# Two-layer trunk: delta-rule recurrence, latent attention, convolution, dense and expert FFN

A Trainium2 kernel in Tile, and a series of changes to it. Each change is traced through the code, then its result is given.

For each of two layers the kernel runs three mixers and then a feed-forward part, many of the matmuls taking fp32 operands split into a high and a low `F32R` half. Inside `mixers`, `drive` interleaves four Python generators, `thread_r`, `thread_m`, `thread_c` and `background`, from yield to yield, by a key of start plus turns times step. TensorE writes PSUM tiles under the bank tags `"mm"`, `"at"`, `"r0"`, `"r1"`, `"pt"` and `"cv"`, and VectorE and ScalarE read them out to SBUF, while GpSimd takes memsets and some elementwise work. SBUF tags are reused along the computation, as `"MT"` holds first `w2` and then the masked chunk matrices. The framework orders accesses by semaphores and hands a slot on after every accessor of its earlier tile has finished.

## The inputs

The reference program's inputs, by name, type and shape:

~~~text
x: float32 [1, 256, 1024]
c: float32 [1, 1024]
positions: int32 [1, 256]
ada_w: float32 [1024, 6144]
ada_b: float32 [6144]
ada_layer_bias: float32 [2, 6144]
norm1_g: float32 [2, 1024]
norm2_g: float32 [2, 1024]
w_in: float32 [2, 1024, 1952]
w_out: float32 [2, 1024, 1024]
conv_w: float32 [2, 31, 256]
conv_b: float32 [2, 256]
conv_ln_g: float32 [2, 256]
conv_ln_b: float32 [2, 256]
mla_q_norm_g: float32 [2, 256]
mla_w_uq: float32 [2, 256, 768]
mla_kv_norm_g: float32 [2, 128]
mla_w_ukv: float32 [2, 128, 1024]
qk_norm_q: float32 [2, 96]
qk_norm_k: float32 [2, 96]
rwkv_mu: float32 [2, 1024]
rwkv_w0: float32 [2, 256]
rwkv_w_up: float32 [2, 64, 256]
rwkv_a0: float32 [2, 256]
rwkv_a_up: float32 [2, 64, 256]
rwkv_g_up: float32 [2, 128, 256]
rwkv_k_k: float32 [2, 256]
rwkv_k_a: float32 [2, 256]
rwkv_r_k: float32 [2, 4, 64]
rwkv_ln_g: float32 [2, 256]
rwkv_ln_b: float32 [2, 256]
ffn_w_gate: float32 [1, 1024, 2816]
ffn_w_up: float32 [1, 1024, 2816]
ffn_w_down: float32 [1, 2816, 1024]
moe_router: float32 [1, 1024, 8]
moe_w_gate: float32 [1, 8, 1024, 3584]
moe_w_up: float32 [1, 8, 1024, 3584]
moe_w_down: float32 [1, 8, 3584, 1024]
~~~

## The kernel

This version passes the check below. Parts that the changes do not touch are left out, as marked.

~~~python
import math
from contextlib import ExitStack
import concourse.bass as bass
import concourse.tile as tile
from concourse import mybir
from concourse._compat import with_exitstack
F32 = mybir.dt.float32
F32R = mybir.dt.float32r
BF16 = mybir.dt.bfloat16
I32 = mybir.dt.int32
AF = mybir.ActivationFunctionType
OP = mybir.AluOpType
AX = mybir.AxisListType
PSUM = bass.MemoryType.PSUM
P = 128
T = 256
D = 1024
KD = 8
L = 2
NE = 8
FF = 2816
NFF = FF // 256
MFF = 3584
NG = MFF // 512
RMS_EPS = 1e-6
LN_EPS = 1e-5
GN_EPS = 64e-5
CK = 31
RING = 3
CONV_V = 13
DEPTH_H = 3
EXTRA = 5
ADA_P = 3
ADA_B = 2
WSPLIT = 2
SCHED = ((0, 1.0, 0), (6, 1.6, 0), (6, 2.0, 0), (0, 1.6, 0))
DEC = math.exp(-0.5)
MID = 63
_VEC = [("cw", 62), ("cb", 2), ("clg", 2), ("clb", 2),
        ("lb", 48), ("n1", 8), ("n2", 8), ("qn", 2), ("kvn", 1), ("gq", 1), ("gk", 1), ("gr", 64), ("mu", 8), ("a0", 2), ("kk", 2),
        ("ka", 2), ("rk", 2)]
VO, _o = {}, 0
# ... lines 43 to 45 left out
NV = _o
_CST = [("mA", 256), ("mcum", 129), ("lev", 160), ("id32", 32), ("hones", 2), ("ifr", 16)]
_CSM = [("iota", 128), ("mlo", 64), ("mhi", 64)]
# ... lines 49 to 52 left out
NC_ = _o
NCM = 256
RN = ("lo", "kT", "rT", "vT")
@with_exitstack
def trunk(ctx: ExitStack, tc: tile.TileContext, A, out, dbg=None, stop=None, soff=0):
    nc = tc.nc
    V, S, G, PE = nc.vector, nc.scalar, nc.gpsimd, nc.tensor
    cst = ctx.enter_context(tc.tile_pool(name="cst", bufs=1))
    big = ctx.enter_context(tc.tile_pool(name="big", bufs=1))
    spl = ctx.enter_context(tc.tile_pool(name="spl", bufs=3))
    sm = ctx.enter_context(tc.tile_pool(name="sm", bufs=2))
    dr = ctx.enter_context(tc.tile_pool(name="dr", bufs=1, space=bass.MemoryType.DRAM))
    ring = ctx.enter_context(tc.tile_pool(name="ring", bufs=RING))
    ps = ctx.enter_context(tc.tile_pool(name="ps", bufs=1, space=PSUM))
    PB = {"mm": 2, "at": 2, "r0": 1, "r1": 1, "pt": 1, "cv": 1}
    FREE4 = ("r0", "r1", "pt", "cv")
    rot = [0]
    def bank(tag, shape, name):
        if tag is None:
            tag = FREE4[rot[0] % 4]
            rot[0] += 1
        return ps.tile(shape, F32, tag=tag, name=name, bufs=PB[tag])
    def dump(name, ap):
        if dbg and name in dbg:
            nc.sync.dma_start(dbg[name], ap)
    extra = [None, 0]
    wcnt = [0]
    def wtile(src, n):
        i = wcnt[0] % (RING + extra[1])
        wcnt[0] += 1
        pool = ring if i < RING else extra[0]
        w = pool.tile([P, 2048], F32, tag="w", name="w", bufs=RING if i < RING else extra[1])
        nc.sync.dma_start(w[:, :n], src)
        return w
    def set_extra(pool, n):
        extra[0], extra[1] = pool, n
        wcnt[0] = 0
    def phase_pool(name):
        return tc.tile_pool(name=name, bufs=1, side="right", reuse_waits="tile")
    cB = big.tile([P, D], F32, tag="cB", name="cB")
    nc.sync.dma_start(cB, A["c"].to_broadcast([P, D]))
    x = big.tile([P, 2, D], F32, tag="x", name="x")
    idt = cst.tile([P, P], F32, name="idt")
    vec = cst.tile([P, L, NV], F32, name="vec")
    adab = cst.tile([P, 48], F32, name="adab")
    hold = []
    posi = cst.tile([P, 2], I32, name="posi")
    router = cst.tile([P, KD, NE], F32, name="router")
# ... lines 101 to 104 left out
    def load_consts():
        cs = big.tile([P, D], F32, tag="cs", name="cs")
        hold.append(cs)
        nc.sync.dma_start(cs[:, :NC_], A["cst"])
        cf = sm.tile([P, T], F32, tag="F", name="cf")
        nc.sync.dma_start(cf[:, :P], A["caus"])
        V.tensor_copy(causb, cf[:, :P])
        nc.sync.dma_start(posi, A["pos"])
        nc.sync.dma_start(router, A["router"])
    def C(n):
        o, w = CO[n]
        return hold[0][:, o:o + w]
    def vc(l, n, j=0, w=1):
        return vec[:, l, VO[n][0] + j:VO[n][0] + j + w]
    ident = idt
    mhalf = cst.tile([P, 32], F32, name="mhalf")
    G.memset(mhalf, -0.5)
    ones = cst.tile([P, P], F32, name="ones")
    G.memset(ones, 1.0)
    o256 = cst.tile([P, P], F32, name="o256")
    G.memset(o256, 1.0 / 256.0)
    identb = cst.tile([P, P], BF16, name="identb")
    V.tensor_copy(identb, ident)
    causb = cst.tile([P, P], BF16, name="causb")
    half = cst.tile([P, L, 6], F32, name="half")
    omu = cst.tile([P, L, 8], F32, name="omu")
    nkk = cst.tile([P, L, 2], F32, name="nkk")
    nka = cst.tile([P, L, 2], F32, name="nka")
    oka = cst.tile([P, L, 2], F32, name="oka")
    gq = cst.tile([P, L, 2], F32, name="gq")
# ... lines 135 to 143 left out
    def powmh(out_, in_, n):
        G.tensor_tensor(out_, in_, mhalf[:in_.shape[0], :n], OP.pow)
    cond = cst.tile([P, 48], F32, name="cond")
    mod = cst.tile([P, L, 48], F32, name="mod")
    bias = cst.tile([P, L, 48], F32, name="bias")
    g32 = cst.tile([P, L, 16], F32, name="g32")
# ... lines 150 to 154 left out
    silu = big.tile([P, D], F32, tag="gate", name="silu")
# ... lines 156 to 159 left out
    def cond_tile(w, j, every):
        acnt[0] += 1
        if every and acnt[0] % every == 0:
            for hf in range(2):
                c_ = slice(hf * 512, (hf + 1) * 512)
                G.tensor_tensor(w[:, c_], w[:, c_], cB[:, c_], OP.mult)
            S.activation(w, w, AF.Copy, accum_out=cond[:, j:j + 1])
        else:
            V.scalar_tensor_tensor(w, w, 1.0, cB, OP.mult, OP.mult, accum_out=cond[:, j:j + 1])
    def mods(l, a, b):
        V.tensor_tensor(mod[:, l, a:b], cond[:, a:b], bias[:, l, a:b], OP.add)
        for i, j in ((0, 8), (1, 32)):
            if a <= j < b:
                V.tensor_tensor(mod[:, l, j:j + 8], mod[:, l, j:j + 8], g32[:, l, 8 * i:8 * i + 8], OP.mult)
    def ada_rest(mx):
        for j in range(16, 48):
            w = mx.tile([P, D], F32, tag="adw", name="adw", bufs=ADA_B)
            nc.sync.dma_start(w, A["ada"][j])
            cond_tile(w, j, ADA_P)
            if j % 8 == 7:
                mods(0, j - 7, j + 1)
            yield
        mods(1, 0, 48)
    def gate_row(l, a, tag):
        t_ = big.tile([P, D], F32, tag=tag, name="g" + tag)
        for hf in range(2):
            pb = bank("cv", [P, 4, P], "pgate")
            for k in range(4):
                j = a + 4 * hf + k
                PE.matmul(pb[:, k], mod[:, l, j:j + 1].to_broadcast([P, P]), ident, start=True, stop=True)
            S.copy(t_[:, hf * 512:(hf + 1) * 512], pb.rearrange("p a b -> p (a b)"))
        return t_
    ang = cst.tile([P, 2, 16], F32, name="ang")
    cosT = cst.tile([P, 2, 16], F32, name="cosT")
    sinT = cst.tile([P, 2, 16], F32, name="sinT")
    def rope_tables():
        posf = cst.tile([P, 2], F32, name="posf")
# ... lines 197 to 199 left out
        n = cst.tile([P, 2, 16], F32, name="rn")
        ni = cst.tile([P, 2, 16], I32, name="rni")
        nh = cst.tile([P, 2, 16], F32, name="rnh")
# ... lines 203 to 220 left out
        PI = 3.1415925
# ... lines 222 to 226 left out
    def splitw(src, n=1024, shape=None, eng=None, pool=None):
        pool = pool or spl
        wh = pool.tile([P, 1024], F32R, tag="wh", name="wh", bufs=3)
        wl = pool.tile([P, 1024], F32R, tag="wl", name="wl", bufs=3)
        h = wh[:, :n]
        lo = wl[:, :n]
        if shape is not None:
            h = h.rearrange("p (a b) -> p a b", a=shape[0])
            lo = lo.rearrange("p (a b) -> p a b", a=shape[0])
        S.copy(h, src)
        (eng or V).tensor_tensor(lo, src, h.bitcast(F32), OP.subtract)
        return h, lo
    def mm3(o, aH, aL, bH, bL, start, stop):
        PE.matmul(o, aH, bH, start=start, stop=False)
        PE.matmul(o, aH, bL, start=False, stop=False)
        PE.matmul(o, aL, bH, start=False, stop=stop)
    def squares(xn, ss, t, hf):
        c_ = slice(hf * 512, (hf + 1) * 512)
        S.activation(xn[:, t, c_], x[:, t, c_], AF.Square, accum_out=ss[:, t, hf:hf + 1])
    def norm_front(xn, ss):
        rs = sm.tile([P, 2], F32, tag="rs", name="rs")
# ... lines 248 to 260 left out
    def modulate(out_, in_, l, a, k, act=False):
        g, sh = mod[:, l, a + 8 + k:a + 9 + k], mod[:, l, a + k:a + k + 1]
        if act or k % 2:
            S.activation(out_, in_, AF.Identity, scale=g, bias=sh)
        else:
            V.tensor_scalar(out_, in_, g, sh, OP.mult, OP.add)
    def norm_k(xT, l, a, k, hH, hL, act=False):
        F = sm.tile([P, T], F32, tag="F", name="F")
        modulate(F, xT[k // 2][:, k % 2], l, a, k, act)
        S.copy(hH[:, k], F)
        V.tensor_tensor(hL[:, k], F, hH[:, k].bitcast(F32), OP.subtract)
    def new_xn():
        return big.tile([P, 2, D], F32, tag="xn", name="xn"), sm.tile([P, 2, 2], F32, tag="ss", name="ss")
    def new_h():
        return (big.tile([P, KD, T], F32R, tag="hH", name="hH"), big.tile([P, KD, T], F32R, tag="hL", name="hL"))
    wsc = [0]
    def wsel():
        wsc[0] += 1
        return G if WSPLIT and wsc[0] % WSPLIT == 0 else V
    def proj256(w, hH, hL, name):
        w = w.rearrange("p (k c) -> p k c", k=KD)
        pu = bank("mm", [P, 2, T], name)
        for h in range(2):
            WH, WL = splitw(w[:, :, h * P:(h + 1) * P], 1024, (KD, P), wsel())
            for k in range(KD):
                mm3(pu[:, h], WH[:, k], WL[:, k], hH[:, k], hL[:, k], k == 0, k == KD - 1)
        return pu
    def rproj(l, xT, hH, hL, mx):
        puR = [bank(tg, [P, 2, T], "puR") for tg in ("mm", "mm", "at", "at")]
        wr = None
        if l == 0:
            w2 = mx.tile([P, 4, D], F32, tag="MT", name="w2")
        def stage(j):
# ... lines 294 to 297 left out
            elif i < 6:
                w = mx.tile([P, D], F32, tag="adw", name="adw", bufs=ADA_B)
            else:
                tg = ("smA", "cs")[i - 6]
                w = big.tile([P, D], F32, tag=tg, name=tg)
            nc.sync.dma_start(w, A["ada"][j])
            cond_tile(w, j, 0)
        for k in range(KD):
# ... lines 306 to 313 left out
            WH, WL = splitw(wr[:, (k % 2) * D:(k % 2 + 1) * D], eng=G if l == 0 else wsel())
# ... lines 315 to 323 left out
    def mixers(l, hH, hL, puR, mx):
        rr = [0]
        mA = C("mA").rearrange("p (f t) -> p f t", f=2)
        lev = C("lev").rearrange("p (l t) -> p l t", l=5)
        def rbank(shape, name):
            rr[0] += 1
            return bank(("r0", "r1")[rr[0] % 2], shape, name)
        def thread_r():
            smA = big.tile([P, D], F32, tag="smA", name="smA")
            nc.sync.dma_start(smA, A["smA"][l])
            lbB = mx.tile([P, T], F32, tag="lbB", name="lbB")
            nc.sync.dma_start(lbB, A["lnb"][l:l + 1].to_broadcast([P, T]))
            u = {}
            for nm, i, pu in zip(RN, (3, 1, 0, 2), puR):
                ut = mx.tile([P, 2, T], F32, tag=nm, name=nm)
                for h in range(2):
                    S.activation(ut[:, h], pu[:, h], AF.Copy, scale=omu[:, l, 2 * i + h:2 * i + h + 1])
                    V.scalar_tensor_tensor(ut[:, h, 1:], pu[:, h, :T - 1], vc(l, "mu", 2 * i + h), ut[:, h, 1:], OP.mult, OP.add)
                u[nm] = ut
                yield
            names = ("rT", "kT", "vT", "lo")
# ... lines 345 to 347 left out
            tw = mx.tile([P, T], F32, tag="tw", name="tw")
            G.memset(tw[64:65, :], 1.0)
            S.activation(tw[0:64], lo[0:64, 0], AF.Tanh)
            psW = rbank([P, 2, T], "psW")
            for c in range(2):
                PE.matmul(psW[:, c], tw[0:65, c * P:(c + 1) * P], smA[0:65, 0:256], start=True, stop=True)
            th1 = mx.tile([P, 2, T], F32, tag="th1", name="th1")
# ... lines 355 to 358 left out
            na = mx.tile([P, 2, T], F32, tag="na", name="na")
# ... lines 360 to 364 left out
            kkn = mx.tile([P, 2, T], F32, tag="kkn", name="kkn")
            sq = mx.tile([P, 2, T], F32, tag="sq", name="sq")
# ... lines 367 to 374 left out
            rs = mx.tile([P, 8], F32, tag="krs", name="krs")
            V.tensor_scalar(rs, psS[:, :8], 1e-24, None, OP.max)
            powmh(rs, rs, 8)
            rsx = mx.tile([P, 8, 64], F32, tag="rsx", name="rsx")
# ... lines 379 to 388 left out
            EE = mx.tile([P, 2, 2, 2, 129], F32, tag="EE", name="EE")
# ... lines 390 to 397 left out
            def c4(t_):
                return t_.rearrange("p j (c t) -> p j c t", c=2)
            yield
            AR = mx.tile([P, 2, 2, 2, P], F32, tag="AR", name="AR")
            yield
            bt = mx.tile([P, 2, T], F32, tag="bt", name="bt")
            kt = mx.tile([P, 2, T], F32, tag="kt", name="kt")
            kp = mx.tile([P, 2, T], F32, tag="rsx", name="kp")
# ... lines 406 to 414 left out
            Dd = mx.tile([P, 2], F32, tag="Dd", name="Dd")
# ... lines 416 to 418 left out
            vtok = mx.tile([P, 2, T], F32, tag="th1", name="vtok")
# ... lines 420 to 425 left out
            bktok = mx.tile([P, 2, T], F32, tag="vT", name="bktok")
            pb = rbank([P, 2, T], "pb")
            for i, src in enumerate((bt, kt)):
                for j in range(2):
                    PE.transpose(pb[:, i, j * P:(j + 1) * P], src[:, j, 0:P], ident)
            S.copy(bktok, pb)
            MT = mx.tile([P, 8, 4, P], F32, tag="MT", name="MT")
            G.memset(MT[64:128, :, :, 0:64], 0.0)
            Rf = mx.tile([P, 1032], F32, tag="EE", name="Rf")[:, :1024].rearrange("p (h t) -> p h t", h=8)
            G.memset(Rf, 0.0)
            T64 = mx.tile([P, 8, 64], F32, tag="kkn", name="T64")[0:64]
            G.memset(T64, 0.0)
            yt = mx.tile([P, 2, T], F32, tag="kT", name="yt")
            S0 = mx.tile([P, 2, 2, 64], F32, tag="S0", name="S0")
            G.memset(S0, 0.0)
            yield
            bon = mx.tile([P, 2, T], F32, tag="sq", name="bon")
            for j in range(2):
                V.scalar_tensor_tensor(bon[:, j], rT[:, j], vc(l, "rk", j), kp[:, j], OP.mult, OP.mult)
            psB = bank("cv", [P, 512], "psB")
            for c in range(2):
                for j in range(2):
                    o = (c * 2 + j) * 2
                    PE.matmul(psB[:, o:o + 2], bon[:, j, c * P:(c + 1) * P], C("hones"), start=True, stop=True)
            bsum = mx.tile([P, 8], F32, tag="bsum", name="bsum")
            S.copy(bsum, psB[:, :8])
            yield
            sg = mx.tile([P, T], F32, tag="tw", name="sg")
            S.activation(sg, lo[:, 1], AF.Tanh, scale=0.5)
            G.tensor_scalar(sg, sg, 0.5, 0.5, OP.mult, OP.add)
            psG = rbank([P, 2, T], "psG")
            for c in range(2):
                PE.matmul(psG[:, c], sg[:, c * P:(c + 1) * P], smA[:, 512:768], start=True, stop=True)
            gt = mx.tile([P, 2, T], F32, tag="lo", name="gt")
            S.copy(gt, psG)
            Pm = mx.tile([P, 2, T], F32, tag="na", name="Pm")
            Qm = mx.tile([P, 2, T], F32, tag="rT", name="Qm")
# ... lines 463 to 468 left out
            def h4(t_):
                return t_.rearrange("p (h i) -> p h i", h=4)
            for c in range(2):
                for h in range(4):
                    j, s = divmod(h, 2)
                    hc = c * 4 + h
                    r0 = 64 * s
                    pa = rbank([P, 4, P], "pA")
                    arhs = AR[r0:r0 + 64, j, c].rearrange("p a t -> p (a t)")
                    PE.matmul(pa[:, 0:2].rearrange("p a t -> p (a t)"), bt[r0:r0 + 64, j, c * P:(c + 1) * P], arhs, start=True, stop=True)
                    PE.matmul(pa[:, 2:4].rearrange("p a t -> p (a t)"), kt[r0:r0 + 64, j, c * P:(c + 1) * P], arhs, start=True, stop=True)
                    for a_, b_ in ((0, 0), (64, 64)):
                        V.tensor_tensor(MT[a_:a_ + 64, hc, :, b_:].rearrange("p (x y) t -> p x y t", x=2),
                                        pa[a_:a_ + 64, :, b_:].rearrange("p (x y) t -> p x y t", x=2),
                                        mA[a_:a_ + 64, :, b_:].unsqueeze(1).to_broadcast([64, 2, 2, P - b_]), OP.mult)
# ... lines 484 to 490 left out
            for c in range(2):
                NT = mx.tile([P, 4, 32], F32, tag=f"NT{c}", name="NT")
                for i in range(4):
                    (S.copy if i % 2 else V.tensor_copy)(NT[q32[i]], MT[q32[i], hss[c], 0, q32[i]])
                nl = mx.tile([P, 5, 4, 32], F32, tag=f"NTl{c}", name="NTl")
                V.tensor_tensor(nl, NT.unsqueeze(1).to_broadcast([P, 5, 4, 32]), lev.unsqueeze(2).to_broadcast([P, 5, 4, 32]), OP.mult)
                R = mx.tile([P, 4, 32], F32, tag=f"R{c}", name="R")
                t_ = mx.tile([P, 4, 32], F32, tag=f"T{c}", name="Tt")
# ... lines 499 to 503 left out
                Xx.append(mx.tile([P, 4, 64], F32, tag=f"X{c}", name="X")[:, :, 0:32])
# ... lines 505 to 523 left out
            for c in range(2):
                x2 = mx.tile([P, 4, 64], F32, tag=f"X{c}", name="X2")[:, :, 0:32]
# ... lines 526 to 536 left out
            for c in range(2):
# ... lines 538 to 543 left out
                for b in range(2):
                    S.copy(Rf[q32[2 * b], hss[c], q32[2 * b + 1]], pz[c][q32[2 * b], 1])
            yield
            pz = [bank(rt[c], [P, 2, 4, 64], "pz2") for c in range(2)]
            for c in range(2):
                for h in range(4):
                    PE.matmul(pz[c][64:128, 0, h], MT[0:64, c * 4 + h, 0, 64:128], T64[:, c * 4 + h], start=True, stop=True)
                x3 = mx.tile([P, 4, 64], F32, tag=f"X{c}", name="X3")
                X3.append(x3)
                S.copy(x3[64:128], pz[c][64:128, 0])
            for c in range(2):
                for h in range(4):
                    PE.matmul(pz[c][0:64, 1, h], X3[c][64:128, h], Rf[64:128, c * 4 + h, 64:128], start=True, stop=True)
                V.tensor_copy(Rf[0:64, hss[c], 64:128], pz[c][0:64, 1])
            yield
            WU = [mx.tile([P, 2, 4, 64], F32, tag=("bt", "kt")[c], name="WU") for c in range(2)]
            pwu = [bank(rt[c], [P, 2, 4, 64], "pwu") for c in range(2)]
            for c in range(2):
                for h in range(4):
                    PE.matmul(pwu[c][:, 0, h], MT[:, c * 4 + h, 2], vtok[:, c, h * 64:(h + 1) * 64],
                              start=(c == 0 or h == 0), stop=(c == 0))
                if c == 0:
                    V.tensor_copy(WU[0][:, 0], pwu[0][:, 0])
                    for h in range(4):
                        PE.matmul(pwu[0][:, 1, h], Rf[:, h], WU[0][:, 0, h], start=True, stop=True)
                    V.tensor_copy(WU[0][:, 1], pwu[0][:, 1])
            yield
            pS = bank("r0", [P, 2, 64], "pS")
            for h in range(4):
                j, s = divmod(h, 2)
                r = slice(64 * s, 64 * s + 64)
                PE.matmul(pS[r, j], bktok[:, 1, h * 64:(h + 1) * 64], vtok[:, 0, h * 64:(h + 1) * 64], start=True, stop=False)
                PE.matmul(pS[r, j], bktok[:, 0, h * 64:(h + 1) * 64], WU[0][:, 1, h], start=False, stop=True)
            for j in range(2):
                for s in range(2):
# ... lines 579 to 583 left out
            yield
            V.tensor_copy(WU[1][:, 0], pwu[1][:, 0])
            for h in range(4):
                PE.matmul(pwu[1][:, 1, h], Rf[:, 4 + h], WU[1][:, 0, h], start=True, stop=True)
            V.tensor_copy(WU[1][:, 1], pwu[1][:, 1])
            for c in range(2):
                py = bank(rt[c], [P, 4, 64], "py")
# ... lines 591 to 596 left out
                for h in range(4):
                    PE.matmul(py[:, h], MT[:, c * 4 + h, 1], WU[c][:, 1, h], start=False, stop=(h == 3))
                y4 = h4(yt[:, c])
                st = sm.tile([P, 8], F32, tag="st", name="st")
                V.tensor_reduce(st[:, 0:4], py, AX.X, OP.add)
                V.tensor_scalar(st[:, 0:4], st[:, 0:4], -1.0 / 64, None, OP.mult)
                V.tensor_tensor(y4, py, st[:, 0:4].unsqueeze(2).to_broadcast([P, 4, 64]), OP.add)
                ysq = mx.tile([P, 2, T], F32, tag="rsx", name="ysq")[:, 0].rearrange("p (h i) -> p h i", h=4)
                yield
                S.activation(ysq, y4, AF.Square)
                V.tensor_reduce(st[:, 4:8], ysq, AX.X, OP.add)
                V.tensor_scalar(st[:, 4:8], st[:, 4:8], 1.0 / 64, GN_EPS, OP.mult, OP.add)
                powmh(st[:, 4:8], st[:, 4:8], 4)
                V.tensor_tensor(y4, y4, st[:, 4:8].unsqueeze(2).to_broadcast([P, 4, 64]), OP.mult)
                V.tensor_tensor(yt[:, c], yt[:, c], Pm[:, c], OP.mult)
                V.tensor_tensor(yt[:, c], yt[:, c], Qm[:, c], OP.add)
                yield
            dump(f"yr{l}", yt)
            res["yt"] = yt
        def thread_m():
            wq = wtile(A["win"][l, 0], 2048)
# ... lines 618 to 620 left out
            cq = mx.tile([P, 3, T], F32, tag="cq", name="cq")
            csq = mx.tile([P, 2, 8, 96], F32, tag="q", name="csq").rearrange("p t h d -> p (t h d)")[:, :768].rearrange("p (a t) -> p a t", a=3)
# ... lines 623 to 626 left out
            rst = mx.tile([P, 4], F32, tag="rst", name="rst")
            pst = bank("pt", [P, 512], "pst")
            for t in range(2):
                for h in range(2):
# ... lines 631 to 633 left out
            yield
            w2 = wkv[:, :1280].rearrange("p (k c) -> p k c", k=KD)
            pu = bank("mm", [P, 2, T], "pukv")
            WH, WL = splitw(w2[:, :, 0:P], 1024, (KD, P))
            for k in range(KD):
                mm3(pu[:, 0], WH[:, k], WL[:, k], hH[:, k], hL[:, k], k == 0, k == KD - 1)
            WH, WL = splitw(w2[:, :, P:P + 32], 256, (KD, 32))
# ... lines 641 to 644 left out
            krT = sm.tile([P, T], F32, tag="F", name="krT")
            S.copy(krT[0:32], pu[0:32, 1])
            kr0 = mx.tile([P, 2, 32], F32, tag="kr0", name="kr0")
            pst = bank("pt", [P, 512], "pst")
            for t in range(2):
                PE.transpose(pst[:, 32 + 32 * t:64 + 32 * t], krT[0:32, t * P:(t + 1) * P], ident[0:32, 0:32])
            S.copy(kr0, pst[:, 32:96].rearrange("p (t d) -> p t d", t=2))
            for t in range(2):
# ... lines 653 to 655 left out
            yield
            krr = mx.tile([P, 2, 32], F32, tag="krr", name="krr")
            tb = mx.tile([P, 2, 2, 4, 16], F32, tag="tb", name="tb")
            for i in range(2):
                g1 = vc(l, "gr", 32 * i, 16).unsqueeze(1).to_broadcast([P, 2, 16])
                g2 = vc(l, "gr", 32 * i + 16, 16).unsqueeze(1).to_broadcast([P, 2, 16])
                G.tensor_tensor(tb[:, i, :, 0], cosT, g1, OP.mult)
                G.tensor_tensor(tb[:, i, :, 1], sinT, g2, OP.mult)
                G.tensor_tensor(tb[:, i, :, 2], sinT, g1, OP.mult)
                G.tensor_tensor(tb[:, i, :, 3], cosT, g2, OP.mult)
            r12 = mx.tile([P, 3, 8, 32], F32, tag="kf", name="r12")
            r1 = r12[:, 0]
            r2 = r12[:, 1]
            def rope(dst, src, tbl, shape, a, b):
                bc = lambda m: tbl[:, m].unsqueeze(1).to_broadcast([P, shape, 16])
                V.tensor_tensor(a[:, :, 0:16], src[:, :, 0:16], bc(0), OP.mult)
                V.tensor_tensor(b[:, :, 0:16], src[:, :, 16:32], bc(1), OP.mult)
                V.tensor_tensor(a[:, :, 16:32], src[:, :, 0:16], bc(2), OP.mult)
                V.tensor_tensor(b[:, :, 16:32], src[:, :, 16:32], bc(3), OP.mult)
                V.tensor_tensor(dst[:, :, 0:16], a[:, :, 0:16], b[:, :, 0:16], OP.subtract)
                V.tensor_tensor(dst[:, :, 16:32], a[:, :, 16:32], b[:, :, 16:32], OP.add)
# ... lines 677 to 679 left out
            q = mx.tile([P, 2, 8, 96], F32, tag="q", name="q")
            isc = 96.0 ** -0.5
            s8 = mx.tile([P, 2, 2, 8], F32, tag="s8", name="s8")
            kv = big.tile([P, 2, 8, P], F32, tag="xn", name="kv")
            for t in range(2):
                for hf in range(2):
                    pq = bank("at", [P, 512], "pq")
                    for k in range(2):
                        PE.matmul(pq[:, :384], cq[:, k, t * P:(t + 1) * P], smB[:, k * 768 + hf * 384:k * 768 + (hf + 1) * 384],
                                  start=(k == 0), stop=(k == 1))
                    S.activation(q[:, t, hf * 4:(hf + 1) * 4].rearrange("p h d -> p (h d)"), pq[:, :384], AF.Copy, scale=rst[:, t:t + 1])
                    pk = bank("at", [P, 512], "pk")
                    PE.matmul(pk, cq[:, 2, t * P:(t + 1) * P], smC[:, hf * 512:(hf + 1) * 512], start=True, stop=True)
                    S.activation(kv[:, t, hf * 4:(hf + 1) * 4].rearrange("p h d -> p (h d)"), pk, AF.Copy, scale=rst[:, 2 + t:3 + t])
                    yield
                j1 = mx.tile([P, 8, 96], F32, tag="ot", name="j1")
# ... lines 696 to 698 left out
                j2 = mx.tile([P, 8, 96], F32, tag="ot", name="j2")
                S.activation(j2[:, :, 0:64], kv[:, t, :, 0:64], AF.Square)
                S.activation(j2[:, :, 64:96], kr0[:, t].unsqueeze(1).to_broadcast([P, 8, 32]), AF.Square)
                V.tensor_reduce(s8[:, 1, t], j2, AX.X, OP.add)
                V.tensor_scalar(s8[:, :, t], s8[:, :, t], 1.0 / 96, RMS_EPS, OP.mult, OP.add)
                G.tensor_tensor(s8[:, :, t], s8[:, :, t], mhalf[:, 0:16].rearrange("p (a h) -> p a h", a=2), OP.pow)
                V.tensor_scalar(s8[:, 0, t], s8[:, 0, t], isc, None, OP.mult)
                yield
            ot = mx.tile([P, 2, 512], F32, tag="ot", name="ot")
            qk = {}
            def head_a(h):
                if h % 4 == 0:
                    kf = mx.tile([P, 2, 4, 96], F32, tag="kf", name="kf")
                    qk["kf"] = kf
                    for t in range(2):
                        r_ = s8[:, 1, t, h:h + 4]
                        V.tensor_tensor(kf[:, t, :, 0:64], kv[:, t, h:h + 4, 0:64], r_.unsqueeze(2).to_broadcast([P, 4, 64]), OP.mult)
                        V.tensor_tensor(kf[:, t, :, 64:96], krr[:, t:t + 1].to_broadcast([P, 4, 32]), r_.unsqueeze(2).to_broadcast([P, 4, 32]), OP.mult)
                qkT = mx.tile([96, 2, T], F32, tag="qkT", name="qkT", bufs=2)
                pt = bank("mm", [P, 2, T], "ptq")
                for i, (src, hh) in enumerate(((q, h), (qk["kf"], h % 4))):
                    for t in range(2):
                        PE.transpose(pt[:96, i, t * P:(t + 1) * P], src[:, t, hh], ident)
                S.activation(qkT[:, 0], pt[:96, 0], AF.Copy, scale=gq[:96, l, 0:1])
                (V.tensor_scalar(qkT[:, 1], pt[:96, 1], gq[:96, l, 1:2], None, OP.mult) if h % 2 else
                 S.activation(qkT[:, 1], pt[:96, 1], AF.Copy, scale=gq[:96, l, 1:2]))
                psc = bank("at", [P, 512], "psc")
                PE.matmul(psc[:, 0:128], qkT[:, 0, 0:P], qkT[:, 1, 0:P], start=True, stop=False)
                PE.matmul(psc[:, 0:128], identb, causb, start=False, stop=True)
                PE.matmul(psc[:, 128:384], qkT[:, 0, P:T], qkT[:, 1], start=True, stop=False)
                PE.matmul(psc[:, 256:384], identb, causb, start=False, stop=True)
                mxx = sm.tile([P, 4], F32, tag="mxx", name="mxx", bufs=4)
                V.tensor_reduce(mxx[:, 0:1], psc[:, 0:128], AX.X, OP.max)
                V.tensor_reduce(mxx[:, 1:2], psc[:, 128:384], AX.X, OP.max)
                V.scalar_tensor_tensor(mxx[:, 0:2], mxx[:, 0:2], -1.0, s8[:, 0, :, h], OP.mult, OP.mult)
                pe = sm.tile([P, 384], F32, tag="pe", name="pe", bufs=3)
                S.activation(pe[:, 0:128], psc[:, 0:128], AF.Exp, scale=s8[:, 0, 0, h:h + 1], bias=mxx[:, 0:1], accum_out=mxx[:, 2:3])
                S.activation(pe[:, 128:384], psc[:, 128:384], AF.Exp, scale=s8[:, 0, 1, h:h + 1], bias=mxx[:, 1:2], accum_out=mxx[:, 3:4])
                V.reciprocal(mxx[:, 2:4], mxx[:, 2:4])
                return psc, pe, mxx
            def head_b(h, psc, pe, mxx):
                ppt = bank("pt", [P, 4, P], "ppt")
                for b in range(3):
                    PE.transpose(ppt[:, b], pe[:, b * P:(b + 1) * P], ident)
                pT = sm.tile([P, 384], F32, tag="pT", name="pT").rearrange("p (b t) -> p b t", b=3)
                (S.copy if h % 2 else V.tensor_copy)(pT, ppt[:, 0:3])
                po = ppt[:, 3].rearrange("p (t d) -> p t d", t=2)
                PE.matmul(po[:, 0], pT[:, 0], kv[:, 0, h, 64:128], start=True, stop=True)
                PE.matmul(po[:, 1], pT[:, 1], kv[:, 0, h, 64:128], start=True, stop=False)
                PE.matmul(po[:, 1], pT[:, 2], kv[:, 1, h, 64:128], start=False, stop=True)
                for t in range(2):
                    S.activation(ot[:, t, h * 64:(h + 1) * 64], po[:, t], AF.Copy, scale=mxx[:, 2 + t:3 + t])
            hq = []
            for h in range(8):
                hq.append((h, *head_a(h)))
                yield
                if len(hq) == DEPTH_H:
                    head_b(*hq.pop(0))
                    yield
            for a_ in hq:
                head_b(*a_)
                yield
            dump(f"ot{l}", ot)
            res["ot"] = ot
        def thread_c():
            wa = wtile(A["win"][l, 1], 2048)
            wg = wtile(A["win"][l, 2], 2048)
            ca = mx.tile([P, 2, 2, T], F32, tag="cacc", name="ca")[:, 0]
            yield
            z = mx.tile([P, 2, 30 + T], F32, tag="z", name="z")
# ... lines 769 to 772 left out
            pug = proj256(wg, hH, hL, "pug")
            S.activation(z[:, :, 30:], pug, AF.Tanh, scale=0.5)
            V.scalar_tensor_tensor(z[:, :, 30:], z[:, :, 30:], 1.0, ca, OP.add, OP.mult)
            cacc = mx.tile([P, 2, 2, T], F32, tag="cacc", name="cacc")
            for j in range(2):
                w0 = VO["cw"][0] + j * CK
                V.tensor_scalar(cacc[:, 0, j], z[:, j, 0:T], vec[:, l, w0:w0 + 1], None, OP.mult)
                S.activation(cacc[:, 1, j], z[:, j, CONV_V:CONV_V + T], AF.Copy, scale=vec[:, l, w0 + CONV_V:w0 + CONV_V + 1])
            for kk in range(1, CK):
                for j in range(2):
                    wv = vc(l, "cw", j * CK + kk)
                    if kk < CONV_V:
                        V.scalar_tensor_tensor(cacc[:, 0, j], z[:, j, kk:kk + T], wv, cacc[:, 0, j], OP.mult, OP.add)
                    elif kk > CONV_V:
                        cp = sm.tile([P, T], F32, tag="F", name="cp")
                        S.activation(cp, z[:, j, kk:kk + T], AF.Copy, scale=wv)
                        G.tensor_tensor(cacc[:, 1, j], cacc[:, 1, j], cp, OP.add)
                if kk % 2:
                    yield
            for j in range(2):
                V.tensor_tensor(cacc[:, 0, j], cacc[:, 0, j], cacc[:, 1, j], OP.add)
                V.tensor_scalar(cacc[:, 0, j], cacc[:, 0, j], 0.5, vc(l, "cb", j), OP.mult, OP.add)
            yield
            yc = cacc[:, 0]
            ysq = cacc[:, 1]
            pm = bank("cv", [P, 512], "pm")
            for j in range(2):
                PE.matmul(pm[:, :T], o256, yc[:, j], start=(j == 0), stop=(j == 1))
            for j in range(2):
                V.tensor_tensor(yc[:, j], yc[:, j], pm[:, :T], OP.subtract)
                S.activation(ysq[:, j], yc[:, j], AF.Square)
            yield
            pvv = bank("cv", [P, 512], "pvv")
            for t in range(2):
                for j in range(2):
                    PE.matmul(pvv[:, t:t + 1], ysq[:, j, t * P:(t + 1) * P], o256[:, 0:1], start=(j == 0), stop=(j == 1))
            crs = mx.tile([P, 2], F32, tag="crs", name="crs")
            V.tensor_scalar(crs, pvv[:, 0:2], LN_EPS, None, OP.add)
            powmh(crs, crs, 2)
            pm2 = bank("cv", [P, 512], "pm2")
            for t in range(2):
                PE.matmul(pm2[:, t * P:(t + 1) * P], crs[:, t:t + 1].to_broadcast([P, P]), ident, start=True, stop=True)
            for j in range(2):
                V.tensor_tensor(yc[:, j], yc[:, j], pm2[:, :T], OP.mult)
                S.activation(ysq[:, j], yc[:, j], AF.Tanh, scale=half[:, l, j:j + 1], bias=half[:, l, 2 + j:3 + j])
                S.activation(yc[:, j], yc[:, j], AF.Identity, scale=half[:, l, j:j + 1], bias=half[:, l, 2 + j:3 + j])
                V.scalar_tensor_tensor(yc[:, j], ysq[:, j], 1.0, yc[:, j], OP.add, OP.mult)
            res["yc"] = yc
            yield
        res = {}
        def background():
            if l == 0:
                yield from ada_rest(mx)
        def drive(threads):
            p0 = tc.cur_priority
            live = [[g, a, float(n), 0, p0 + b] for g, a, n, b in threads]
            while live:
                th = min(live, key=lambda t_: t_[1] + t_[3] * t_[2])
                th[3] += 1
                tc.cur_priority = th[4]
                try:
                    next(th[0])
                    th[4] = tc.cur_priority
                except StopIteration:
                    live.remove(th)
            tc.cur_priority = p0 + 60000
        drive([(f(), a, n, b) for f, a, n, b in ((thread_r, *SCHED[0]), (thread_m, *SCHED[1]), (thread_c, *SCHED[2]), (background, *SCHED[3]))])
        yt, ot, yc = res["yt"], res["ot"], res["yc"]
        mixH = big.tile([P, KD, T], F32R, tag="hH", name="mixH")
        mixL = big.tile([P, KD, T], F32R, tag="hL", name="mixL")
# ... lines 843 to 860 left out
    def gated_add(acc, gb, sq, ts=(0, 1)):
        xn, ss = sq
        for t in ts:
            for hf in range(2):
                cs_ = slice(hf * 512, (hf + 1) * 512)
                tmp = xn[:, t, cs_]
                V.tensor_tensor(tmp, acc[t][hf], gb[:, cs_], OP.mult)
                V.tensor_tensor(x[:, t, cs_], x[:, t, cs_], tmp, OP.add)
                squares(xn, ss, t, hf)
    def accs():
        return [[bank(tg, [P, 512], "acc") for _ in range(2)] for tg in ("mm", "at")]
    def outproj(l, mixH, mixL, gb, sq):
        acc = accs()
        w = None
        def mm(k, t, WH, WL):
            ts_ = slice(t * P, (t + 1) * P)
            for hf in range(2):
                cs_ = slice(hf * 512, (hf + 1) * 512)
                mm3(acc[t][hf], mixH[:, k, ts_], mixL[:, k, ts_], WH[:, cs_], WL[:, cs_], k == 0, k == KD - 1)
        last = []
        for k in range(KD):
            if k % 2 == 0:
                w = wtile(A["wout"][l, k // 2], 2048)
            W = splitw(w[:, (k % 2) * D:(k % 2 + 1) * D], eng=wsel())
# ... lines 885 to 893 left out
    def dense_ffn(hH, hL, gb, fp, sq):
        acc = accs()
        pend = None
        def down(p, last, ts=(0, 1), W=None):
            f, H, Lo, wd, kk = p
            WH, WL = W or splitw(wd[:, kk * D:(kk + 1) * D])
            for t in ts:
                ts_ = slice(t * P, (t + 1) * P)
                for hf in range(2):
                    cs_ = slice(hf * 512, (hf + 1) * 512)
                    mm3(acc[t][hf], H[:, ts_], Lo[:, ts_], WH[:, cs_], WL[:, cs_], f == 0, last)
        for i in range(NFF):
# ... lines 906 to 908 left out
            for kk in range(2):
                f = 2 * i + kk
                pgu = bank(None, [P, 2, T], "pgu")
                for a, w in ((0, wg), (1, wu)):
                    WH, WL = splitw(w[:, :, kk * P:(kk + 1) * P], 1024, (KD, P))
                    for k in range(KD):
                        mm3(pgu[:, a], WH[:, k], WL[:, k], hH[:, k], hL[:, k], k == 0, k == KD - 1)
                sgt = fp.tile([P, T], F32, tag="sgt", name="sgt", bufs=2)
                S.activation(sgt, pgu[:, 0], AF.Silu)
                V.tensor_tensor(sgt, sgt, pgu[:, 1], OP.mult)
                H = fp.tile([P, T], F32R, tag="h1H", name="h1H", bufs=2)
                Lo = fp.tile([P, T], F32R, tag="h1L", name="h1L", bufs=2)
# ... lines 921 to 926 left out
        W = [splitw(p[3][:, p[4] * D:(p[4] + 1) * D]) for p in pend]
# ... lines 928 to 931 left out
    def moe(hF, xn, gb, mp, pl):
        mA = C("mA").rearrange("p (f t) -> p f t", f=2)
        csm = mp.tile([P, NCM], F32, tag="csm", name="csm")
        nc.scalar.dma_start(csm, A["csm"])
        iota = csm[:, 0:P]
        pr = mp.tile([P, 2, NE], F32, tag="pr", name="pr")
        lm = mp.tile([P, 2, 4], F32, tag="lm", name="lm")
# ... lines 939 to 945 left out
        a = mp.tile([P, 2, NE, NE], F32, tag="ra", name="ra")
        b = mp.tile([P, 2, NE, NE], F32, tag="rb", name="rb")
        mlo = csm[:, 128:192].rearrange("p (e f) -> p e f", e=NE)
        mhi = csm[:, 192:256].rearrange("p (e f) -> p e f", e=NE)
        sel = mp.tile([P, 2, NE], F32, tag="sel", name="sel")
# ... lines 951 to 960 left out
        wgt = mp.tile([P, 2, NE], F32, tag="wgt", name="wgt")
# ... lines 962 to 970 left out
        slot = mp.tile([P, 2, NE], F32, tag="slot", name="slot")
# ... lines 972 to 979 left out
        cmx = mp.tile([P, 1], F32, tag="cmx", name="cmx")
        cmi = mp.tile([P, 1], I32, tag="cmi", name="cmi")
# ... lines 982 to 984 left out
        def overflow(fp):
            for e in range(NE):
                s2 = fp.tile([P, 2], F32, tag="s2", name="s2")
                oh = fp.tile([P, 2, P], F32, tag="oh2", name="oh2")
# ... lines 989 to 991 left out
                xg = fp.tile([P, KD, P], F32, tag="xg", name="xg")
# ... lines 993 to 997 left out
                ohT = fp.tile([P, 2, P], F32, tag="ohT2", name="ohT2")
# ... lines 999 to 1005 left out
                for g in range(NG):
                    pgu = [bank("mm", [P, 512], "pG2"), bank("at", [P, 512], "pU2")]
                    for pp_, nm in zip(pgu, ("mg", "mu")):
                        for hf in range(2):
                            w = fp.tile([P, 2048], F32, tag="fw", name="fw", bufs=3)
# ... lines 1011 to 1014 left out
                    h1 = fp.tile([P, 512], F32, tag="h12", name="h12")
# ... lines 1016 to 1020 left out
                    hT = fp.tile([P, 4, P], F32, tag="hT2", name="hT2")
                    V.tensor_copy(hT, pt)
                    for q2 in range(2):
                        w = fp.tile([P, 2048], F32, tag="fw", name="fw", bufs=3)
# ... lines 1025 to 1030 left out
                for hf in range(2):
                    cs_ = slice(hf * 512, (hf + 1) * 512)
                    yy = fp.tile([P, 512], F32, tag="h12", name="yy")
# ... lines 1034 to 1045 left out
        def nextw(nm, e, g, hf):
            key, w = pre.pop(0) if pre else (order.pop(0), None)
            assert key == (nm, e, g, hf)
            return w if w is not None else wtile(A[nm][e, g, hf], 2048)
# ... lines 1050 to 1052 left out
        with tc.If(cnt > P - soff):
            with tc.tile_pool(name="ovf", bufs=1) as fp:
                overflow(fp)
        with tc.tile_pool(name="mp2", bufs=1) as mp2:
            experts(mp2, xn, gb, slot, wgt, iota, nextw)
    def experts(mp, xn, gb, slot, wgt, iota, nextw):
        def gather(e):
            oh = mp.tile([P, 2, P], F32, tag="oh", name="oh", bufs=2)
            for t in range(2):
                V.tensor_scalar(oh[:, t], iota, slot[:, t, e:e + 1], None, OP.is_equal)
            if e % 2:
                xH = big.tile([P, KD, P], F32R, tag="smA", name="xH")
                xL = big.tile([P, KD, P], F32R, tag="gate", name="xL")
            else:
                xHL = big.tile([P, 2, KD, P], F32R, tag="hH", name="xHL")
                xH, xL = xHL[:, 0], xHL[:, 1]
            for k4 in range(2):
# ... lines 1070 to 1075 left out
                gF = mp.tile([P, 4, P], F32, tag="gF", name="gF")
# ... lines 1077 to 1085 left out
            ohT = mp.tile([P, 2, P], F32R, tag="ohT", name="ohT", bufs=2)
            V.tensor_copy(ohT, po[:, 0:256].rearrange("p (t s) -> p t s", t=2))
            sw = mp.tile([P, 1], F32, tag="sw", name="sw", bufs=2)
            V.tensor_copy(sw, po[:, 256:257])
            return xH, xL, ohT, sw
        def combine(e, y, ohT, sw):
            yHL = big.tile([P, 2, D], F32R, tag="hL", name="yHL")
            yH, yL = yHL[:, 0], yHL[:, 1]
            for hf in range(2):
                cs_ = slice(hf * 512, (hf + 1) * 512)
                ys = mp.tile([P, 512], F32, tag="ys", name="ys", bufs=2)
# ... lines 1097 to 1109 left out
        def msplit(src):
            mc[0] += 1
            return splitw(src, 1024, None, G if mc[0] % 4 == 0 else V, (spl, mp)[mc[0] % 2])
# ... lines 1113 to 1115 left out
        def gateup(e, g):
# ... lines 1117 to 1119 left out
            for pp_, nm in ((pG, "mg"), (pU, "mu")):
                for hf in range(2):
                    w = nextw(nm, e, g, hf)
                    for q2 in range(2):
                        WH, WL = msplit(w[:, q2 * 1024:(q2 + 1) * 1024])
# ... lines 1125 to 1128 left out
            h1 = mp.tile([P, 512], F32, tag="h1", name="h1", bufs=2)
# ... lines 1130 to 1132 left out
        def down(e, g, h1):
# ... lines 1134 to 1137 left out
            H = mp.tile([P, 4, P], F32R, tag="mH", name="mH", bufs=2)
            Lo = mp.tile([P, 4, P], F32R, tag="mL", name="mL", bufs=2)
# ... lines 1140 to 1144 left out
            for i in range(4):
                w = wds[i // 2]
                WH, WL = msplit(w[:, (i % 2) * D:(i % 2 + 1) * D])
# ... lines 1148 to 1166 left out
    for l in range(L):
# ... lines 1168 to 1177 left out
        with phase_pool(f"ph{l}") as ph:
# ... lines 1179 to 1193 left out
            else:
                hF = big.tile([P, KD, T], F32, tag="hH", name="hF")
# ... lines 1196 to 1207 left out
    def put(n, a):
        o, w = CO[n]
        c[:, o:o + w] = np.asarray(a, f).reshape(P, w)
# ... lines 1211 to 1221 left out
def _consts_moe():
    import numpy as np
    p, e = np.arange(P), np.arange(NE)
    iota = np.broadcast_to(p[None, :], (P, P))
    lo = np.broadcast_to((e[None, :] < e[:, None]).reshape(1, NE * NE), (P, NE * NE))
    hi = np.broadcast_to((e[None, :] > e[:, None]).reshape(1, NE * NE), (P, NE * NE))
    return np.concatenate([iota, lo, hi], 1).astype(np.float32)
def _causal():
    import numpy as np
    p = np.arange(P)
    return np.where(p[None, :] <= p[:, None], 0.0, -1e30).astype(np.float32)
# ... lines 1233 to 1237 left out
    def cm(a):
        return a.reshape(-1, P).T
# ... lines 1240 to 1252 left out
        def put(n, a):
            o, w = VO[n]
            vec[l, :a.shape[0], o:o + w] = a
# ... lines 1256 to 1300 left out
def kernel(**inputs):
# ... lines 1302 to 1305 left out
    args = {n: nc.dram_tensor(n, a.shape, mybir.dt.from_np(a.dtype), kind="ExternalInput").ap() for n, a in arrays.items()}
    out = nc.dram_tensor("out", (T, D), F32, kind="ExternalOutput").ap()
# ... lines 1308 to 1312 left out
~~~

## The check

Each version is built for the chip and then run in the instruction-level simulator with its race detector on. The run must end, and the outputs must be finite and agree with the reference within bounds. A version can fail by a data race (a PSUM bank conflict among them), a semaphore race, a deadlock, NaN or inf, wrong values, a read of memory that it has not written, or a refusal by the build. The simulator fills memory that was never written with NaN and refuses most reads of bytes that still belong to an earlier tile. Tile gives a tile its slot at its first write; tiles of one tag take their slots in the order in which the code first writes them, while other ready work may be reordered; a deadlock over slots is found when the kernel is built.

## Change 1, to the kernel above

~~~diff
--- before.py
+++ after.py
@@ -27,13 +27,13 @@
 GN_EPS = 64e-5
 CK = 31
 RING = 3
-CONV_V = 13
+CONV_V = (13, 13)
 DEPTH_H = 3
 EXTRA = 5
 ADA_P = 3
 ADA_B = 2
 WSPLIT = 2
-SCHED = ((0, 1.0, 0), (6, 1.6, 0), (6, 2.0, 0), (0, 1.6, 0))
+SCHED = (((0, 0.4, 0), (10, 2.0, 0), (12, 2.0, 0), (0, 2.5, 10000)), ((0, 1.0, 0), (6, 1.6, 0), (6, 2.0, 0), (0, 1.6, 0)))
 DEC = math.exp(-0.5)
 MID = 63
 _VEC = [("cw", 62), ("cb", 2), ("clg", 2), ("clb", 2),
@@ -430,7 +430,6 @@
                     PE.transpose(pb[:, i, j * P:(j + 1) * P], src[:, j, 0:P], ident)
             S.copy(bktok, pb)
             MT = mx.tile([P, 8, 4, P], F32, tag="MT", name="MT")
-            G.memset(MT[64:128, :, :, 0:64], 0.0)
             Rf = mx.tile([P, 1032], F32, tag="EE", name="Rf")[:, :1024].rearrange("p (h t) -> p h t", h=8)
             G.memset(Rf, 0.0)
             T64 = mx.tile([P, 8, 64], F32, tag="kkn", name="T64")[0:64]
@@ -777,13 +776,13 @@
             for j in range(2):
                 w0 = VO["cw"][0] + j * CK
                 V.tensor_scalar(cacc[:, 0, j], z[:, j, 0:T], vec[:, l, w0:w0 + 1], None, OP.mult)
-                S.activation(cacc[:, 1, j], z[:, j, CONV_V:CONV_V + T], AF.Copy, scale=vec[:, l, w0 + CONV_V:w0 + CONV_V + 1])
+                S.activation(cacc[:, 1, j], z[:, j, CONV_V[l]:CONV_V[l] + T], AF.Copy, scale=vec[:, l, w0 + CONV_V[l]:w0 + CONV_V[l] + 1])
             for kk in range(1, CK):
                 for j in range(2):
                     wv = vc(l, "cw", j * CK + kk)
-                    if kk < CONV_V:
+                    if kk < CONV_V[l]:
                         V.scalar_tensor_tensor(cacc[:, 0, j], z[:, j, kk:kk + T], wv, cacc[:, 0, j], OP.mult, OP.add)
-                    elif kk > CONV_V:
+                    elif kk > CONV_V[l]:
                         cp = sm.tile([P, T], F32, tag="F", name="cp")
                         S.activation(cp, z[:, j, kk:kk + T], AF.Copy, scale=wv)
                         G.tensor_tensor(cacc[:, 1, j], cacc[:, 1, j], cp, OP.add)
@@ -836,7 +835,7 @@
                 except StopIteration:
                     live.remove(th)
             tc.cur_priority = p0 + 60000
-        drive([(f(), a, n, b) for f, a, n, b in ((thread_r, *SCHED[0]), (thread_m, *SCHED[1]), (thread_c, *SCHED[2]), (background, *SCHED[3]))])
+        drive([(f(), a, n, b) for f, a, n, b in ((thread_r, *SCHED[l][0]), (thread_m, *SCHED[l][1]), (thread_c, *SCHED[l][2]), (background, *SCHED[l][3]))])
         yt, ot, yc = res["yt"], res["ot"], res["yc"]
         mixH = big.tile([P, KD, T], F32R, tag="hH", name="mixH")
         mixL = big.tile([P, KD, T], F32R, tag="hL", name="mixL")
~~~

The change makes `SCHED` and `CONV_V` per-layer, gives layer 0 new turn weights, and removes `G.memset(MT[64:128, :, :, 0:64], 0.0)`. Two things are to be checked: whether the tags and banks that the threads share are first written, under layer 0's new turn order in `drive`, in an order that lets every slot be released, and whether every part of `MT` that a matmul reads has been written in that tile.

`drive` takes the smallest `th[1] + th[3] * th[2]`. In layer 0 `thread_r` goes up by 0.4 from 0 and `thread_m` starts at 10, so the four turns in which `thread_r` reads `puR` come before `thread_m` takes `"mm"` or `"at"`. In `"cv"`, `psB`, `pm`, `pvv` and `pm2` are each written and last read inside one turn. Those banks come free under the new order.

Each head writes `MT` twice. The pair `(0, 0)` covers partitions 0 to 63 and columns 0 to 127; `(64, 64)` covers partitions 64 to 127 and columns 64 to 127. The remaining quarter, `MT[64:128, :, :, 0:64]`, was left to the deleted memset. Layer 0's `w2`, 4 × 1024 floats per partition, has the same tag as `MT`, 8 × 4 × 128 floats, so that quarter stays with `w2`.

The matmul into `pwu[c][:, 0, h]` takes `MT[:, c * 4 + h, 2]`, all 128 partitions and columns. It reads bytes of `w2`; on a chip they would enter output rows 0 to 63 as stale terms.

Verdict: it reads memory that it has not written, or goes out of bounds.

Result: the version read memory that it had not written, or went out of bounds.

~~~text
RuntimeError: Attempt to read data for sbuf tensor MT_653 (id: 103) accessed memory that's potentially conflicting with
  - w2_178 (line 292, id: 37)
~~~

## Change 2, to the kernel above

This one passes the check and is taken as given; a later change starts from it.

~~~diff
--- before.py
+++ after.py
@@ -477,10 +477,8 @@
                     arhs = AR[r0:r0 + 64, j, c].rearrange("p a t -> p (a t)")
                     PE.matmul(pa[:, 0:2].rearrange("p a t -> p (a t)"), bt[r0:r0 + 64, j, c * P:(c + 1) * P], arhs, start=True, stop=True)
                     PE.matmul(pa[:, 2:4].rearrange("p a t -> p (a t)"), kt[r0:r0 + 64, j, c * P:(c + 1) * P], arhs, start=True, stop=True)
-                    for a_, b_ in ((0, 0), (64, 64)):
-                        V.tensor_tensor(MT[a_:a_ + 64, hc, :, b_:].rearrange("p (x y) t -> p x y t", x=2),
-                                        pa[a_:a_ + 64, :, b_:].rearrange("p (x y) t -> p x y t", x=2),
-                                        mA[a_:a_ + 64, :, b_:].unsqueeze(1).to_broadcast([64, 2, 2, P - b_]), OP.mult)
+                    V.tensor_tensor(MT[:, hc].rearrange("p (x y) t -> p x y t", x=2), pa.rearrange("p (x y) t -> p x y t", x=2),
+                                    mA.unsqueeze(1).to_broadcast([P, 2, 2, P]), OP.mult)
                     yield
             yield
             fl = "p h t -> p (h t)"
~~~

## Change 3, on top of change 2

~~~diff
--- before.py
+++ after.py
@@ -27,13 +27,13 @@
 GN_EPS = 64e-5
 CK = 31
 RING = 3
-CONV_V = 13
+CONV_V = (13, 13)
 DEPTH_H = 3
 EXTRA = 5
 ADA_P = 3
 ADA_B = 2
 WSPLIT = 2
-SCHED = ((0, 1.0, 0), (6, 1.6, 0), (6, 2.0, 0), (0, 1.6, 0))
+SCHED = (((0, 0.4, 0), (10, 2.0, 0), (12, 2.0, 0), (0, 2.5, 10000)), ((0, 1.0, 0), (6, 1.6, 0), (6, 2.0, 0), (0, 1.6, 0)))
 DEC = math.exp(-0.5)
 MID = 63
 _VEC = [("cw", 62), ("cb", 2), ("clg", 2), ("clb", 2),
@@ -430,7 +430,6 @@
                     PE.transpose(pb[:, i, j * P:(j + 1) * P], src[:, j, 0:P], ident)
             S.copy(bktok, pb)
             MT = mx.tile([P, 8, 4, P], F32, tag="MT", name="MT")
-            G.memset(MT[64:128, :, :, 0:64], 0.0)
             Rf = mx.tile([P, 1032], F32, tag="EE", name="Rf")[:, :1024].rearrange("p (h t) -> p h t", h=8)
             G.memset(Rf, 0.0)
             T64 = mx.tile([P, 8, 64], F32, tag="kkn", name="T64")[0:64]
@@ -775,13 +774,13 @@
             for j in range(2):
                 w0 = VO["cw"][0] + j * CK
                 V.tensor_scalar(cacc[:, 0, j], z[:, j, 0:T], vec[:, l, w0:w0 + 1], None, OP.mult)
-                S.activation(cacc[:, 1, j], z[:, j, CONV_V:CONV_V + T], AF.Copy, scale=vec[:, l, w0 + CONV_V:w0 + CONV_V + 1])
+                S.activation(cacc[:, 1, j], z[:, j, CONV_V[l]:CONV_V[l] + T], AF.Copy, scale=vec[:, l, w0 + CONV_V[l]:w0 + CONV_V[l] + 1])
             for kk in range(1, CK):
                 for j in range(2):
                     wv = vc(l, "cw", j * CK + kk)
-                    if kk < CONV_V:
+                    if kk < CONV_V[l]:
                         V.scalar_tensor_tensor(cacc[:, 0, j], z[:, j, kk:kk + T], wv, cacc[:, 0, j], OP.mult, OP.add)
-                    elif kk > CONV_V:
+                    elif kk > CONV_V[l]:
                         cp = sm.tile([P, T], F32, tag="F", name="cp")
                         S.activation(cp, z[:, j, kk:kk + T], AF.Copy, scale=wv)
                         G.tensor_tensor(cacc[:, 1, j], cacc[:, 1, j], cp, OP.add)
@@ -834,7 +833,7 @@
                 except StopIteration:
                     live.remove(th)
             tc.cur_priority = p0 + 60000
-        drive([(f(), a, n, b) for f, a, n, b in ((thread_r, *SCHED[0]), (thread_m, *SCHED[1]), (thread_c, *SCHED[2]), (background, *SCHED[3]))])
+        drive([(f(), a, n, b) for f, a, n, b in ((thread_r, *SCHED[l][0]), (thread_m, *SCHED[l][1]), (thread_c, *SCHED[l][2]), (background, *SCHED[l][3]))])
         yt, ot, yc = res["yt"], res["ot"], res["yc"]
         mixH = big.tile([P, KD, T], F32R, tag="hH", name="mixH")
         mixL = big.tile([P, KD, T], F32R, tag="hL", name="mixL")
~~~

The change makes `SCHED` and `CONV_V` per-layer, gives layer 0 new turn weights, and removes the memset of `MT[64:128, :, :, 0:64]`. Two things are to be checked: whether the masked `V.tensor_tensor` writes all of `MT[:, hc]` for every head before a matmul reads it, and whether layer 0's new turn order in `drive` leaves an order of first writes in which every shared slot is released.

Both matmuls into `pa` have 128 columns of `bt` or `kt` as stationary operand and 256 moving columns, so `pa[:, 0:2]` and `pa[:, 2:4]` fill 128 partitions by 512 columns. The `V.tensor_tensor` then writes all of `MT[:, hc]`, 4 × 128 elements per partition, and `hc = c * 4 + h` runs from 0 to 7. That is the whole tile, ahead of the `pwu` and `py` matmuls that read it later in `thread_r`. The deleted memset wrote only bytes that this multiply overwrites, so `MT` keeps its values.

`CONV_V[l]` is 13 in both layers, and layer 1 keeps its old numbers. In layer 0 `thread_r` has keys 0, 0.4, 0.8 and 1.2 while it empties the four `puR` banks; `thread_m` follows at 10 and `thread_c` at 12, so `wq` still precedes `wa` and `wg`. `psB`, `pm`, `pvv` and `pm2` in `"cv"`, `pukv`, `pug` and `ptq` in `"mm"`, and `krT` and `cp` in `"F"`, are each written and last read in one turn. A turn runs whole, so each such slot's last read precedes the next first write in code order.

Verdict: it passes the check.

Result: the version passed the check.

## Change 4, on top of change 3

~~~diff
--- before.py
+++ after.py
@@ -29,11 +29,13 @@
 RING = 3
 CONV_V = (13, 13)
 DEPTH_H = 3
+WARM = 2
+WOFF = 100000
 EXTRA = 5
 ADA_P = 3
 ADA_B = 2
 WSPLIT = 2
-SCHED = (((0, 0.4, 0), (10, 2.0, 0), (12, 2.0, 0), (0, 2.5, 10000)), ((0, 1.0, 0), (6, 1.6, 0), (6, 2.0, 0), (0, 1.6, 0)))
+SCHED = (((0, 1.0, 0), (6, 1.6, 0), (6, 2.0, 0), (0, 1.6, 0)), ((0, 1.0, 0), (6, 1.6, 0), (6, 2.0, 0), (0, 1.6, 0)))
 DEC = math.exp(-0.5)
 MID = 63
 _VEC = [("cw", 62), ("cb", 2), ("clg", 2), ("clb", 2),
@@ -340,7 +342,7 @@
                     S.activation(ut[:, h], pu[:, h], AF.Copy, scale=omu[:, l, 2 * i + h:2 * i + h + 1])
                     V.scalar_tensor_tensor(ut[:, h, 1:], pu[:, h, :T - 1], vc(l, "mu", 2 * i + h), ut[:, h, 1:], OP.mult, OP.add)
                 u[nm] = ut
-                yield
+                yield ut[:, 1]
             names = ("rT", "kT", "vT", "lo")
             rT, kT, vT, lo = (u[n] for n in names)
             dump(f"rT{l}", rT)
@@ -688,7 +690,7 @@
                     pk = bank("at", [P, 512], "pk")
                     PE.matmul(pk, cq[:, 2, t * P:(t + 1) * P], smC[:, hf * 512:(hf + 1) * 512], start=True, stop=True)
                     S.activation(kv[:, t, hf * 4:(hf + 1) * 4].rearrange("p h d -> p (h d)"), pk, AF.Copy, scale=rst[:, 2 + t:3 + t])
-                    yield
+                    yield q[:, t, hf * 4:(hf + 1) * 4].rearrange("p h d -> p (h d)")
                 j1 = mx.tile([P, 8, 96], F32, tag="ot", name="j1")
                 S.activation(j1, q[:, t], AF.Square)
                 V.tensor_reduce(s8[:, 0, t], j1, AX.X, OP.add)
@@ -700,7 +702,7 @@
                 V.tensor_scalar(s8[:, :, t], s8[:, :, t], 1.0 / 96, RMS_EPS, OP.mult, OP.add)
                 G.tensor_tensor(s8[:, :, t], s8[:, :, t], mhalf[:, 0:16].rearrange("p (a h) -> p a h", a=2), OP.pow)
                 V.tensor_scalar(s8[:, 0, t], s8[:, 0, t], isc, None, OP.mult)
-                yield
+                yield kv[:, t, 0]
             ot = mx.tile([P, 2, 512], F32, tag="ot", name="ot")
             qk = {}
             def head_a(h):
@@ -748,7 +750,7 @@
             hq = []
             for h in range(8):
                 hq.append((h, *head_a(h)))
-                yield
+                yield hq[-1][2]
                 if len(hq) == DEPTH_H:
                     head_b(*hq.pop(0))
                     yield
@@ -792,21 +794,21 @@
             yield
             yc = cacc[:, 0]
             ysq = cacc[:, 1]
-            pm = bank("cv", [P, 512], "pm")
+            pm = bank("pt", [P, 512], "pm")
             for j in range(2):
                 PE.matmul(pm[:, :T], o256, yc[:, j], start=(j == 0), stop=(j == 1))
             for j in range(2):
                 V.tensor_tensor(yc[:, j], yc[:, j], pm[:, :T], OP.subtract)
                 S.activation(ysq[:, j], yc[:, j], AF.Square)
             yield
-            pvv = bank("cv", [P, 512], "pvv")
+            pvv = bank("pt", [P, 512], "pvv")
             for t in range(2):
                 for j in range(2):
                     PE.matmul(pvv[:, t:t + 1], ysq[:, j, t * P:(t + 1) * P], o256[:, 0:1], start=(j == 0), stop=(j == 1))
             crs = mx.tile([P, 2], F32, tag="crs", name="crs")
             V.tensor_scalar(crs, pvv[:, 0:2], LN_EPS, None, OP.add)
             powmh(crs, crs, 2)
-            pm2 = bank("cv", [P, 512], "pm2")
+            pm2 = bank("pt", [P, 512], "pm2")
             for t in range(2):
                 PE.matmul(pm2[:, t * P:(t + 1) * P], crs[:, t:t + 1].to_broadcast([P, P]), ident, start=True, stop=True)
             for j in range(2):
@@ -820,6 +822,7 @@
         def background():
             if l == 0:
                 yield from ada_rest(mx)
+        wb = bank("cv", [P, 512], "wb")
         def drive(threads):
             p0 = tc.cur_priority
             live = [[g, a, float(n), 0, p0 + b] for g, a, n, b in threads]
@@ -828,8 +831,12 @@
                 th[3] += 1
                 tc.cur_priority = th[4]
                 try:
-                    next(th[0])
+                    ap = next(th[0])
                     th[4] = tc.cur_priority
+                    if ap is not None and WARM:
+                        tc.cur_priority += WOFF
+                        for _ in range(WARM):
+                            PE.matmul(wb[:, 0:P], ident, ap[:, 0:P], start=True, stop=True)
                 except StopIteration:
                     live.remove(th)
             tc.cur_priority = p0 + 60000
~~~

The change adds low-priority matmuls into a `"cv"` tile `wb` that read yielded access patterns, moves `pm`, `pvv` and `pm2` to `"pt"`, and resets layer 0's `SCHED`. Two things are to be checked: whether the first 128 columns of each yielded pattern are written and still owned by its tile when read, and whether `wb` and `psB` can take turns in the single `"cv"` slot.

`ut[:, 1]` has 256 columns, all written by the `S.activation` into `ut[:, h]` in that turn. The `q` view has 4 × 96 = 384 columns, and `kv[:, t, 0]` exactly 128; their activations precede the yields. `hq[-1][2]` is `pe`, whose columns 0 to 127 the first `AF.Exp` writes. Each matmul into `wb[:, 0:P]` is an accessor of the tile it reads, so a successor in the slot, such as `bktok` in `"vT"` or a fourth `pe`, waits for it.

`wb` is first written after `thread_r`'s first turn and keeps `"cv"` until the matmuls on head 7's `pe`; `psB` waits. The diff gives `thread_r` a view only at `yield ut[:, 1]`, in its first four turns, which precede `psB`, so those `wb` matmuls do not need `psB`. `thread_m` builds `q`, `kv` and `pe` from its own tiles in `"mm"` and `"at"`, which `thread_r` empties in those four turns. In `"pt"`, `ppt`, `pm`, `pvv` and `pm2` are each read out within a turn. This ready work passes the waiting `psB`, head 7 ends, and `wb` hands `"cv"` over.

Verdict: it passes the check.

Result: the version passed the check.
